# A change to a kernel

A Trainium2 kernel in Tile for eight cores. Each change is traced through the code before it is run; then its result is given, and at the end why.

## The inputs

From the reference program:

~~~python
D_MODEL = 2048
BATCH = 1
SEQ = 256
DEPTH = 1
HEAD_DIM = 128
N_HEADS_MOBA = D_MODEL // (2 * HEAD_DIM)
N_HEADS_FOX = D_MODEL // (2 * HEAD_DIM)
MOBA_WIDTH = N_HEADS_MOBA * HEAD_DIM
FOX_WIDTH = N_HEADS_FOX * HEAD_DIM
MOBA_BLOCK = 256
MOBA_TOPK = 3
MOBA_Q_CHUNK = 64
FOX_Q_BLOCK = 128
D_FF = 4 * D_MODEL
RMS_EPS = 1e-6
IN_WIDTHS = (MOBA_WIDTH, MOBA_WIDTH, MOBA_WIDTH,
             FOX_WIDTH, FOX_WIDTH, FOX_WIDTH,
             N_HEADS_FOX,
             D_MODEL, D_MODEL)
D_IN = sum(IN_WIDTHS)
kernel_name = "moba_fox_gated_hybrid_layer"
_drawn_inputs = setup_float32
def setup_float32(seed: int = 0) -> dict:
    key = jax.random.key(0)
    ks = jax.random.split(key, 11)
    f32 = jnp.float32
    def normal(k, shape, scale):
        return jax.random.normal(k, shape, f32) * scale
    return {
        "x": normal(ks[0], (BATCH, SEQ, D_MODEL), 1.0),
        "norm_mix_g": 1.0 + normal(ks[1], (D_MODEL,), 0.02),
        "w_in": normal(ks[2], (D_MODEL, D_IN), D_MODEL ** -0.5),
        "b_forget": 2.0 + normal(ks[3], (N_HEADS_FOX,), 0.5),
        "w_proj_a": normal(ks[4], (MOBA_WIDTH, D_MODEL), MOBA_WIDTH ** -0.5),
        "w_proj_b": normal(ks[5], (FOX_WIDTH, D_MODEL), FOX_WIDTH ** -0.5),
        "w_out": normal(ks[6], (D_MODEL, D_MODEL), D_MODEL ** -0.5),
        "norm_mlp_g": 1.0 + normal(ks[7], (D_MODEL,), 0.02),
        "w_up": normal(ks[8], (D_MODEL, D_FF), D_MODEL ** -0.5),
        "w_down": normal(ks[9], (D_FF, D_MODEL), D_FF ** -0.5),
        "norm_final_g": 1.0 + normal(ks[10], (D_MODEL,), 0.02),
    }
def setup_float32(seed=0):
    import zlib
    import numpy as np
    out = dict(_drawn_inputs(seed))
    spreads = {}
    factors = {'norm_mix_g': 5.752, 'norm_mlp_g': 3.209, 'norm_final_g': 2.87}
    for name, (base, spread) in spreads.items():
        noise = np.random.default_rng([zlib.crc32(name.encode()), seed]).standard_normal(out[name].shape)
        drawn = base * np.exp(spread * noise) if base else spread * noise
        out[name] = __import__('jax').numpy.asarray(drawn.astype(out[name].dtype))
    for name, factor in factors.items():
        out[name] = (out[name] * factor).astype(out[name].dtype)
    return out
def setup_inputs():
    return {k: jnp.asarray(v).astype(jnp.bfloat16) for k, v in setup_float32(0).items()}
~~~

## The kernel

This version passes the check below.

~~~python
import numpy as np
import ml_dtypes
from concourse import mybir, bass
BF = mybir.dt.bfloat16
F32 = mybir.dt.float32
F32R = mybir.dt.float32r
ALU = mybir.AluOpType
ACT = mybir.ActivationFunctionType
AX = mybir.AxisListType
D = 2048
KT = 16
EPS = 1e-6
SCALE = 128.0 ** -0.5
NEG = -1e30
ALL = ("core_a", "core_b", "hbm")
def input_shard_spec():
    return {
        "w_proj_a": (None, ALL),
        "w_proj_b": (None, ALL),
        "w_out": (None, ALL),
        "norm_mlp_g": (ALL,),
        "w_up": (None, ALL),
        "w_down": (ALL, None),
    }
def _consts():
    bf = ml_dtypes.bfloat16
    p = np.arange(128)
    base = np.zeros((128, 136), np.float32)
    base[p, 7 + (p % 16) * 8] = 1.0
    late = base.astype(bf)
    par = np.zeros((8, 4), np.float32)
    for c in range(8):
        if c < 4:
            par[c, 0] = 2.0 ** -(2 * c + 1)
            par[c, 1] = 2.0 ** -(2 * c + 2)
        else:
            par[c, 2] = -1.0
            par[c, 3] = -1.0
    return late, par
def kernel(tc, ins, outs):
    nc = tc.nc
    x = ins["x"]
    w_in = ins["w_in"]
    out = outs[0]
    late_np, par_np = _consts()
    late_d = nc.inline_tensor(late_np, name="c_late")
    par_d = nc.inline_tensor(par_np, name="c_par")
    V, S, T = nc.vector, nc.scalar, nc.tensor
    with (
        tc.sbuf_pool(name="w", bufs=1) as wp,
        tc.sbuf_pool(name="act", bufs=1) as ap,
        tc.sbuf_pool(name="tmp", bufs=2) as tp,
        tc.psum_pool(name="ps", bufs=8) as pp,
        tc.manual_schedule(engines={mybir.EngineType.PE, mybir.EngineType.DVE, mybir.EngineType.Activation, mybir.EngineType.SP}),
    ):
        def bank(name):
            return pp.tile([128, 512], F32, name=name, tag="ps")
        queued = []
        held = {}
        def wait_for(inst, name, why):
            tc.add_manual_dep(inst, name, mybir.DependencyInfo(mybir.DependencyClass.Sync, mybir.DependencyReason.DATA), reason=why)
        def mark(name, i):
            for inst in held.get(name, ()):
                wait_for(inst, i.ins.name, "exchange first")
        def load(dst, src, after=None, small=False):
            i = nc.sync.dma_start(out=dst, in_=src, allow_slow_non_contiguous=True)
            if small:
                return
            depth = 7 if len(queued) < 19 else 4
            if len(queued) >= depth:
                wait_for(i.ins, queued[-depth].name, "bounded load queue")
            if after:
                held.setdefault(after, []).append(i.ins)
            queued.append(i.ins)
        early = ap.tile([128, 384], BF, name="early")
        ones = ap.tile([128, 128], BF, name="ones")
        grpf = ap.tile([128, 128], F32, name="grpf")
        late = ap.tile([128, 136], BF, name="late")
        par = ap.tile([128, 4], F32, name="par")
        bfg = ap.tile([128, 2], BF, name="bfg")
        gst = ap.tile([128, 128], BF, name="gst")
        gcol = ap.tile([128, 3], BF, name="gcol")
        g3 = ap.tile([128, 256], BF, name="g3")
        x_sb = ap.tile([128, 2, D // 2], BF, name="x_sb")
        x_my = ap.tile([128, 2, 128], BF, name="x_my")
        x_own = ap.tile([128, 2, 256], BF, name="x_own")
        xT = ap.tile([128, 8, 256], BF, name="xT")
        xm_src = ap.tile([128, 276], BF, name="xm_src")
        xm_all = ap.tile([128, 8, 276], BF, name="xm_all")
        wq = wp.tile([128, KT, 770], BF, name="wq", tag="wA")
        wg = wp.tile([128, KT, 2, 256], BF, name="wg", tag="wB")
        wpa = wp.tile([128, 8, 256], BF, name="wpa")
        wpb = wp.tile([128, 8, 256], BF, name="wpb")
        wo = wp.tile([128, KT, 256], BF, name="wo")
        wu = wp.tile([128, KT, 1024], BF, name="wu")
        ident = early[:, 0:128]
        tri = early[:, 128:256]
        mask = early[:, 256:384]
        P = nc.gpsimd
        P.memset(ones[:], 1.0)
        P.affine_select(ident, ones[:], pattern=[[-1, 128]], compare_op=ALU.is_equal, fill=0.0, base=0, channel_multiplier=1)
        P.affine_select(tri, ones[:], pattern=[[1, 128]], compare_op=ALU.is_ge, fill=0.0, base=0, channel_multiplier=-1)
        P.memset(mask, 0.0)
        P.affine_select(mask, mask, pattern=[[-1, 128]], compare_op=ALU.is_ge, fill=NEG, base=0, channel_multiplier=1)
        g4 = grpf[:].rearrange("p (a b) -> p a b", b=8)
        P.affine_select(g4, ones[:].rearrange("p (a b) -> p a b", b=8), pattern=[[-8, 16], [0, 8]], compare_op=ALU.is_ge, fill=0.0,
                        base=0, channel_multiplier=1)
        P.affine_select(g4, g4, pattern=[[8, 16], [0, 8]], compare_op=ALU.is_ge, fill=0.0, base=7, channel_multiplier=-1)
        nc.scalar.preload_act_table_set("natural_log_exp_and_others")
        pid_act = nc.scalar.partition_id()
        warm = ap.tile([128, 256], BF, name="warm")
        V.memset(warm[:], 1.0)
        epsb = ap.tile([128, 1], F32, name="epsb")
        V.memset(epsb[:], EPS)
        pid_dve = nc.vector.partition_id()
        w3 = w_in[:, :].rearrange("(k p) n -> p k n", p=128)
        xv = x[0, :, :].rearrange("(h p) d -> p h d", p=128)
        def load_x(c):
            load(x_sb[:, :, c * 512:(c + 1) * 512], xv[:, :, c * 512:(c + 1) * 512])
        def load_w(c, js, after=None):
            ks = slice(4 * c, 4 * c + 4)
            for j in js:
                load(wq[:, ks, j * 256:(j + 1) * 256], w3[:, ks, bass.ds(qoff + j * 1024, 256)], after)
        load_x(0)
        load(gst[0:16, :], ins["norm_mix_g"][:].rearrange("(k p) -> k p", p=128), small=True)
        qoff_act = pid_act * 256 + (pid_act // 4) * 2048
        for j in range(2):
            nc.scalar.dma_start(out=wq[:, 0:4, j * 256:(j + 1) * 256], in_=w3[:, 0:4, bass.ds(qoff_act + j * 1024, 256)])
            if j == 0:
                nc.scalar.dma_start(out=x_my[:], in_=xv[:, :, bass.ds(pid_act * 128 + 1024, 128)])
        pid_sp = nc.sync.partition_id()
        qoff = pid_sp * 256 + (pid_sp // 4) * 2048
        load(gcol[:, 0:1], ins["norm_mix_g"][bass.ds(pid_sp * 128 + 1024, 128)].unsqueeze(1), small=True)
        load_x(1)
        load(xm_src[:, 260:276].rearrange("p (k n) -> p k n", n=8),
             w_in[bass.ds(pid_sp * 256, 256), 6144:6152].rearrange("(k p) n -> p k n", p=128), small=True)
        load_w(0, (2,))
        load_w(1, (0, 1))
        load_w(2, (0,))
        load_w(2, (1,), "xm_src")
        load_w(1, (2,))
        load_w(2, (2,))
        load(par[:], par_d[bass.ds(pid_sp, 1), :].broadcast_to([128, 4]), small=True)
        load(bfg[:], ins["b_forget"][bass.ds((pid_sp % 4) * 2, 2)].unsqueeze(0).broadcast_to([128, 2]), small=True)
        load_w(3, (1, 2, 0))
        for j in range(2):
            for c in range(4):
                ks = slice(c * 4, c * 4 + 4)
                load(wg[:, ks, j, :], w3[:, ks, bass.ds(pid_sp * 256 + 6152 + j * 2048, 256)])
        for wt, nm in ((wpa, "w_proj_a"), (wpb, "w_proj_b")):
            for c in range(2):
                ks = slice(c * 4, c * 4 + 4)
                load(wt[:, ks, :], ins[nm][:, :].rearrange("(k p) n -> p k n", p=128)[:, ks, :])
        load(gcol[:, 1:3], ins["norm_mlp_g"][:].rearrange("(k p) -> p k", p=128), small=True)
        load(x_own[:], xv[:, :, bass.ds(pid_sp * 256, 256)])
        for c in range(4):
            ks = slice(c * 4, c * 4 + 4)
            load(wo[:, ks, :], ins["w_out"][:, :].rearrange("(k p) n -> p k n", p=128)[:, ks, :],
                 after={0: "o_src0", 2: "o_src1"}.get(c))
        wu3 = ins["w_up"][:, :].rearrange("(r a p) n -> p a r n", a=2, p=128)
        wu4 = wu[:].rearrange("p (r a) n -> p a r n", a=2)
        for c in range(16):
            a, rs, fs = c % 4 // 2, slice(c % 2 * 4, c % 2 * 4 + 4), slice(c // 4 * 256, c // 4 * 256 + 256)
            load(wu4[:, a, rs, fs], wu3[:, a, rs, fs], after={0: "m_src0", 2: "m_src1", 3: "x2_src0", 4: "x2_src1"}.get(c))
        wd3 = ins["w_down"][:, :].rearrange("(k p) n -> p k n", p=128)
        wdA = wp.tile([128, 6, D], BF, name="wdA", tag="wA")
        wdB = wp.tile([128, 2, D], BF, name="wdB", tag="wB")
        wd = [wdA[:, f, :] for f in range(6)] + [wdB[:, f, :] for f in range(2)]
        for n in range(4):
            ns = slice(n * 512, n * 512 + 512)
            for c in range(0, 6, 2):
                load(wdA[:, c:c + 2, ns], wd3[:, c:c + 2, ns])
            load(wdB[:, :, ns], wd3[:, 6:8, ns])
        load(late[:], late_d[:, :], small=True)
        load(g3[:], ins["norm_final_g"][:].rearrange("(j c) -> j c", c=256).unsqueeze(0).broadcast_to([16, 8, 256]), small=True)
        groups = [list(range(8))]
        o_src = [ap.tile([128, 256], BF, name=f"o_src{h}") for h in range(2)]
        o_all = [ap.tile([128, 8, 256], BF, name=f"o_all{h}") for h in range(2)]
        m_src = [ap.tile([128, 256], BF, name=f"m_src{h}") for h in range(2)]
        m_all = ap.tile([128, 8, 256], BF, name="m_all")
        m_half = [ap.tile([128, 8, 128], BF, name=f"m_half{t}") for t in range(2)]
        x2_src = [ap.tile([128, 256], BF, name=f"x2_src{h}") for h in range(2)]
        x2_half = [[ap.tile([128, 8, 128], BF, name=f"x2_half{h}{t}") for t in range(2)] for h in range(2)]
        xr_src = [ap.tile([128, 256], BF, name=f"xr_src{h}") for h in range(2)]
        xr_own = [ap.tile([128, 256], BF, name=f"xr_own{h}") for h in range(2)]
        rs_src0 = ap.tile([128, D], BF, name="rsh_src")
        rs_own0 = ap.tile([128, 8, 256], BF, name="rsh_own")
        rs_src = [ap.tile([128, 512], BF, name=f"rs_src{n}") for n in range(4)]
        rs_own = [ap.tile([128, 512], BF, name=f"rs_own{n}") for n in range(4)]
        f_src = [ap.tile([128, 256], BF, name=f"f_src{h}") for h in range(2)]
        f_all = [ap.tile([128, 8, 256], BF, name=f"f_all{h}") for h in range(2)]
        shared = [xm_all] + o_all + [m_all] + m_half + x2_half[0] + x2_half[1] + xr_own + [rs_own0] + rs_own + f_all
        with (
            tc.collective(replica_groups=groups, shared_outs=[t[:] for t in shared], sems=22) as cc,
        ):
            sem_i = [0]
            def gather(dst, src):
                s = cc.sems[sem_i[0]]
                sem_i[0] += 1
                inc = cc.remote_dma_broadcast_einops(dst, src, remote_sem=s, repeat="R p f -> S p R f")
                cc.wait_inc(s, inc, acquire=[dst])
            def a2a(dst, src, pattern="R (S t) f -> S (R t) f"):
                s = cc.sems[sem_i[0]]
                sem_i[0] += 1
                inc = cc.remote_dma_broadcast_einops(dst, src, remote_sem=s, rearrange=pattern)
                cc.wait_inc(s, inc, acquire=[dst])
            wps = bank("wps")
            for _ in range(10):
                T.matmul(wps[:, 0:256], lhsT=warm[:, 0:128], rhs=warm[:], start=True, stop=True)
            gT = ap.tile([128, 16], F32, name="gT")
            def gain_cols():
                gps = bank("gps")
                gpsb = gps[:].bitcast(BF)
                T.transpose(gpsb[:, 0:16], gst[0:16, :], early[0:16, 0:16])
                V.tensor_copy(gT[:], gpsb[:, 0:16])
            def xt(kk):
                return xT[:, kk, :] if kk < 8 else xm_all[:, kk - 8, 0:256]
            q_ps, k_ps = bank("q_ps"), bank("k_ps")
            v_ps = [bank("v_ps0"), bank("v_ps1")]
            ss = ap.tile([128, 2, 2], F32, name="ss")
            def x_tiles(kk0):
                tps = bank("tps")
                tpsb = tps[:].bitcast(BF).rearrange("p (k t) -> p k t", t=256)
                for k in range(2):
                    for h in range(2):
                        T.transpose(tpsb[:, k, h * 128:(h + 1) * 128], x_sb[:, h, (kk0 + k) * 128:(kk0 + k + 1) * 128], ident)
                if kk0 == 0:
                    gain_cols()
                for k in range(2):
                    kk = kk0 + k
                    if kk0 % 4 == 0:
                        V.tensor_scalar_mul(xT[:, kk, :], tpsb[:, k, :], gT[:, kk:kk + 1])
                    else:
                        S.activation(xT[:, kk, :], tpsb[:, k, :], ACT.Copy, scale=gT[:, kk:kk + 1])
            def x_squares(c):
                for h in range(2):
                    sq = tp.tile([128, 512], BF, name="sq")
                    S.activation(sq[:], x_sb[:, h, c * 512:(c + 1) * 512], ACT.Square, accum_out=ss[:, h, c:c + 1])
            def x_chunk(c):
                x_tiles(4 * c)
                x_tiles(4 * c + 2)
                x_squares(c)
            def q_mm(kk, j):
                ps = (q_ps, k_ps)[j]
                for t in range(2):
                    o = j * 256 + t * 128
                    T.matmul(ps[:, t * 256:(t + 1) * 256], lhsT=wq[:, kk, o:o + 128], rhs=xt(kk),
                             start=kk == 0 and t == 0, stop=kk == KT - 1, skip_group_check=True)
            def v_mm(kk):
                w = 256 if kk < 4 else 258
                for h in range(2):
                    T.matmul(v_ps[h][:, 0:w], lhsT=xt(kk)[:, h * 128:(h + 1) * 128], rhs=wq[:, kk, 512:512 + w],
                             start=kk == 0, stop=kk == KT - 1, skip_group_check=True)
            def f_mm(kk):
                for h in range(2):
                    T.matmul(v_ps[h][:, 256:258], lhsT=xt(kk)[:, h * 128:(h + 1) * 128], rhs=wq[:, kk, 768:770],
                             start=False, stop=False, skip_group_check=True)
            def q_chunk(c):
                for j in range(2):
                    for i in range(4):
                        q_mm(4 * c + i, j)
                        if c == 2 and j == 0:
                            f_mm(i)
            def v_chunk(c):
                for kk in range(4 * c, 4 * c + 4):
                    v_mm(kk)
            ssm = ap.tile([128, 2], F32, name="ssm")
            gown = ap.tile([128, 1], F32, name="gown")
            gT2 = ap.tile([128, 2], F32, name="gT2")
            x_tiles(0)
            x_tiles(2)
            for j in range(2):
                for kk in range(4):
                    q_mm(kk, j)
                if j == 0:
                    mps = bank("mps")
                    mpsb = mps[:].bitcast(BF)
                    for h in range(2):
                        T.transpose(mpsb[:, h * 128:(h + 1) * 128], x_my[:, h, :], ident)
                    V.tensor_copy(gown[:], gcol[:, 0:1])
                    V.tensor_scalar_mul(xm_src[:, 0:256], mpsb[:, 0:256], gown[:])
                    for h in range(2):
                        sqm = tp.tile([128, 128], BF, name="sqm")
                        S.activation(sqm[:], x_my[:, h, :], ACT.Square, accum_out=ssm[:, h:h + 1])
                    V.tensor_copy(xm_src[:, 256:258], ssm[:])
                    mark("xm_src", V.tensor_tensor(xm_src[:, 258:260], ssm[:], xm_src[:, 256:258], ALU.subtract))
                    gather(xm_all[:], xm_src[:])
                    x_squares(0)
            x_chunk(1)
            v_chunk(0)
            q_chunk(1)
            rstd = ap.tile([128, 2], F32, name="rstd")
            sst = ap.tile([128, 2], F32, name="sst")
            ssr = ap.tile([128, 2], F32, name="ssr")
            V.tensor_reduce(sst[:], ss[:], axis=AX.X, op=ALU.add)
            wf = wq[:, :, 768:770]
            V.tensor_copy(wf.rearrange("p (r a) f -> p r a f", a=2),
                          xm_all[:, :, 260:276].rearrange("p r (a f) -> p r a f", f=8)[:, :, :, bass.ds(pid_dve % 4 * 2, 2)])
            V.tensor_reduce(ssr[:], xm_all[:, :, 256:260].rearrange("p r (a h) -> p h r a", a=2), axis=AX.XY, op=ALU.add)
            V.tensor_tensor(sst[:], sst[:], ssr[:], ALU.add)
            S.activation(rstd[:], sst[:], ACT.Ln, scale=1.0 / D, bias=epsb[:])
            S.activation(rstd[:], rstd[:], ACT.Exp, scale=-0.5)
            rq = ap.tile([128, 2], F32, name="rq")
            rqh = ap.tile([128, 2], BF, name="rqh")
            rql = ap.tile([128, 2], BF, name="rql")
            V.tensor_scalar_mul(rq[:], rstd[:], SCALE ** 0.5)
            V.tensor_scalar_mul(rqh[:], rstd[:], SCALE ** 0.5)
            V.tensor_tensor(rql[:], rq[:], rqh[:], ALU.subtract)
            q_chunk(2)
            v_chunk(1)
            v_chunk(2)
            r_ps = bank("r_ps")
            for h in range(2):
                for rx in (rqh, rql):
                    T.matmul(r_ps[:, h * 128:(h + 1) * 128], lhsT=rx[:, h:h + 1].broadcast_to([128, 128]), rhs=ident,
                             start=rx is rqh, stop=rx is rql)
            rbc = ap.tile([128, 256], F32, name="rbc")
            V.tensor_copy(rbc[:], r_ps[:, 0:256])
            for kk in range(12, 16):
                q_mm(kk, 1)
            v_chunk(3)
            for kk in range(12, 16):
                q_mm(kk, 0)
            tg = [[ap.tile([128, 256], F32, name=f"tg{h}{j}") for j in range(2)] for h in range(2)]
            g_ps = {}
            def gate_steps():
                for j, h in ((0, 0), (1, 0), (0, 1), (1, 1)):
                    ps = bank("g_ps")
                    g_ps[j, h] = ps
                    for t in range(2):
                        for kk in range(KT):
                            T.matmul(ps[:, t * 128:(t + 1) * 128], lhsT=wg[:, kk, j, t * 128:(t + 1) * 128],
                                     rhs=xt(kk)[:, h * 128:(h + 1) * 128], start=kk == 0, stop=kk == KT - 1)
                            yield
            steps = gate_steps()
            def fill(n):
                for _ in range(n):
                    next(steps, None)
            def gate_out(j, h):
                V.tensor_tensor(tg[h][j][:].rearrange("p (a b) -> p a b", b=128), g_ps[j, h][:, 0:256].rearrange("p (a b) -> p a b", b=128),
                                rbc[:, h * 128:(h + 1) * 128].unsqueeze(1).broadcast_to([128, 2, 128]), ALU.mult)
                S.activation(tg[h][j][:], tg[h][j][:], ACT.Tanh, scale=0.5 / SCALE ** 0.5)
            q4 = q_ps[:].rearrange("p (t h n) -> p t h n", t=2, h=2)
            k4 = k_ps[:].rearrange("p (t h n) -> p t h n", t=2, h=2)
            qT = ap.tile([128, 2, 2, 128], F32R, name="qT")
            kT = ap.tile([128, 2, 2, 128], F32R, name="kT")
            z = ap.tile([128, 2, 2], F32, name="z")
            za = ap.tile([128, 2, 2], F32, name="za")
            lt = ap.tile([128, 2, 2], F32, name="lt")
            lf = ap.tile([128, 2, 2], BF, name="lf")
            vt = ap.tile([128, 2, 256], BF, name="vt")
            slope = par[:, 0:2].unsqueeze(1).broadcast_to([128, 2, 2])
            for t in range(2):
                V.tensor_tensor(kT[:, t, :, :].rearrange("p a b -> p (a b)"), k_ps[:, t * 256:(t + 1) * 256], rbc[:], ALU.mult)
            for h in range(2):
                V.scalar_tensor_tensor(z[:, h, :], v_ps[h][:, 256:258], rstd[:, h:h + 1], bfg[:], ALU.mult, ALU.add)
            S.activation(za[:], z[:], ACT.Abs)
            S.activation(za[:], za[:], ACT.Exp, scale=-1.0)
            S.activation(za[:], za[:], ACT.Ln, bias=1.0)
            V.scalar_tensor_tensor(lt[:], z[:], 0.0, za[:], ALU.min, ALU.subtract)
            V.scalar_tensor_tensor(lf[:], lt[:], par[:, 2:3], slope, ALU.mult, ALU.add)
            for h in range(2):
                S.activation(qT[:, :, h, :], q4[:, :, h, :], ACT.Copy)
            s_ps = [bank("s_ps0"), bank("s_ps1")]
            s3 = [s_ps[0][:, 0:256].rearrange("p (h j) -> p h j", h=2), s_ps[1][:].rearrange("p (h j) -> p h j", h=2)]
            pr = [ap.tile([128, 2, 256], BF, name=f"pr{h}") for h in range(2)]
            pT = [ap.tile([128, 2, 2, 128], BF, name=f"pT{h}") for h in range(2)]
            def bcast(t, h, hd):
                return t[:, h, hd:hd + 1].broadcast_to([128, 128])
            c_ps = bank("c_ps")
            c4 = c_ps[:].rearrange("p (b h j) -> p b h j", b=2, h=2)
            mask2 = mask.unsqueeze(1).broadcast_to([128, 2, 128])
            nb0 = ap.tile([128, 2, 128], F32, name="nb0")
            nb1 = ap.tile([128, 2, 256], F32, name="nb1")
            def decays():
                for b in range(2):
                    for hd in range(2):
                        T.matmul(c4[:, b, hd, :], lhsT=bcast(lf, b, hd), rhs=tri, start=True, stop=True)
            def bias0():
                V.tensor_tensor(nb0[:], c4[:, 0, :, :], mask2, ALU.add)
                S.activation(nb1[:, :, 0:128], c4[:, 0, :, :], ACT.Copy)
            def bias1():
                for hd in range(2):
                    V.scalar_tensor_tensor(nb1[:, hd, 128:256], c4[:, 1, hd, :], nb1[:, hd, 127:128], mask, ALU.add, ALU.add)
            def scores(h):
                n = 128 * (h + 1)
                for hd in range(2):
                    T.matmul(s3[h][:, hd, 0:n], lhsT=qT[:, hd, h, :], rhs=kT[:, hd, 0:h + 1, :].rearrange("p a b -> p (a b)"),
                             start=True, stop=True)
            def softmax(h):
                n = 128 * (h + 1)
                lg = tp.tile([128, 2, 256], F32, name="lg")
                mx = tp.tile([128, 2], F32, name="mx")
                sm = tp.tile([128, 2], F32, name="sm")
                V.scalar_tensor_tensor(lg[:, :, 0:n], s3[h][:, :, 0:n], rq[:, h:h + 1], (nb0, nb1)[h][:], ALU.mult, ALU.add)
                V.tensor_reduce(mx[:], lg[:, :, 0:n], axis=AX.X, op=ALU.max, negate=True)
                for hd in range(2):
                    S.activation(pr[h][:, hd, 0:n], lg[:, hd, 0:n], ACT.Exp, bias=mx[:, hd:hd + 1], accum_out=sm[:, hd:hd + 1])
                return sm
            def normalize(h, sm):
                n = 128 * (h + 1)
                V.reciprocal(sm[:], sm[:])
                for hd in range(2):
                    V.tensor_scalar(pr[h][:, hd, 0:n], pr[h][:, hd, 0:n], sm[:, hd:hd + 1], 0.5, ALU.mult, ALU.mult)
            t_ps = {}
            def transp(h):
                t_ps[h] = bank("t_ps")
                tb = t_ps[h][:].bitcast(BF).rearrange("p (h j q) -> p h j q", h=2, q=128)
                for hd in range(2):
                    for j in range(h + 1):
                        T.transpose(tb[:, hd, j, :], pr[h][:, hd, j * 128:(j + 1) * 128], ident)
                if h == 0:
                    S.activation(pT[h][:, :, 0:1, :], tb[:, :, 0:1, :], ACT.Copy)
                else:
                    V.tensor_copy(pT[h][:], tb[:, :, 0:2, :])
            def pv(h):
                o_ps = bank("o_ps")
                for hd in range(2):
                    for j in range(h + 1):
                        T.matmul(o_ps[:, hd * 128:(hd + 1) * 128], lhsT=vt[:, j, hd * 128:(hd + 1) * 128], rhs=pT[h][:, hd, j, :],
                                 start=j == 0, stop=j == h)
                mark(f"o_src{h}", V.tensor_copy(o_src[h][:], o_ps[:, 0:256]))
                gather(o_all[h][:], o_src[h][:])
            def proj(h):
                p_ps = [[bank(f"p_ps{ab}{t}") for t in range(2)] for ab in range(2)]
                o4 = o_all[h][:].rearrange("p r (a b) -> p (r a) b", b=128)
                tt = [tp.tile([128, 256], F32, name=f"tt{ab}") for ab in range(2)]
                for t in range(2):
                    cs = slice(t * 128, (t + 1) * 128)
                    for ab in range(2):
                        wsb = wpa if ab == 0 else wpb
                        ps = p_ps[ab][t][:, 0:128]
                        for kk in range(8):
                            T.matmul(ps, lhsT=wsb[:, kk, cs], rhs=o4[:, ab * 8 + kk, :], start=kk == 0, stop=kk == 7)
                        V.scalar_tensor_tensor(tt[ab][:, cs], tg[h][ab][:, cs], 1.0, ps, ALU.add, ALU.mult)
                    last = V.tensor_tensor(m_src[h][:, cs], tt[0][:, cs], tt[1][:, cs], ALU.add)
                    if h == 1:
                        gather(m_half[t][:], m_src[h][:, cs])
                mark(f"m_src{h}", last)
                if h == 0:
                    gather(m_all[:], m_src[h][:])
            fill(10)
            decays()
            bias0()
            fill(7)
            scores(0)
            for h in range(2):
                S.activation(vt[:, h, :], v_ps[h][:, 0:256], ACT.Copy, scale=rstd[:, h:h + 1])
            sm0 = softmax(0)
            bias1()
            fill(6)
            scores(1)
            fill(21)
            normalize(0, sm0)
            transp(0)
            sm1 = softmax(1)
            fill(10)
            pv(0)
            normalize(1, sm1)
            fill(31)
            transp(1)
            gate_out(0, 0)
            fill(11)
            pv(1)
            gate_out(1, 0)
            fill(10)
            proj(0)
            gate_out(0, 1)
            fill(32)
            gate_out(1, 1)
            nc.scalar.preload_act_table_set("natural_log_exp_and_others")
            proj(1)
            V.tensor_copy(gT2[:], gcol[:, 1:3])
            x2r = [ap.tile([128, 2, 128], BF, name=f"x2r{h}") for h in range(2)]
            for h in range(2):
                m4 = m_all[:].rearrange("p r (a b) -> p r a b", b=128)
                w_ps = [bank("w_ps0"), bank("w_ps1")]
                for t in range(2):
                    wps = w_ps[t][:, 0:128]
                    T.matmul(wps, lhsT=x_own[:, h, t * 128:(t + 1) * 128], rhs=ident, start=True, stop=False)
                    for i in range(KT):
                        a, r = i // 8, i % 8
                        T.matmul(wps, lhsT=wo[:, 2 * r + a, t * 128:(t + 1) * 128],
                                 rhs=m4[:, r, a, :] if h == 0 else m_half[a][:, r, :], start=False, stop=i == KT - 1)
                    if t == 0:
                        S.activation(x2_src[h][:, 0:128], wps, ACT.Copy, scale=gT2[:, 0:1])
                    else:
                        mark(f"x2_src{h}", V.tensor_scalar_mul(x2_src[h][:, 128:256], wps, gT2[:, 1:2]))
                    gather(x2_half[h][t][:], x2_src[h][:, t * 128:(t + 1) * 128])
                S.activation(x2r[h][:, 0, :], w_ps[0][:, 0:128], ACT.Copy)
                V.tensor_copy(x2r[h][:, 1, :], w_ps[1][:, 0:128])
            xr_sem, xr_inc = cc.sems[sem_i[0]], []
            sem_i[0] += 1
            def own_rows(h):
                xt_ps = bank("xt_ps")
                xtb = xt_ps[:].bitcast(BF)
                for t in range(2):
                    T.transpose(xtb[:, t * 128:(t + 1) * 128], x2r[h][:, t, :], ident)
                V.tensor_copy(xr_src[h][:], xtb[:, 0:256])
                xr_inc.append(cc.remote_dma_broadcast_einops(xr_own[h][:], xr_src[h][:], remote_sem=xr_sem,
                                                             rearrange="R (S t) f -> S (t R) f"))
                if h == 1:
                    cc.wait_inc(xr_sem, sum(xr_inc), acquire=[t[:] for t in xr_own])
            own_rows(0)
            u = [ap.tile([128, 8, 128], BF, name=f"u{h}") for h in range(2)]
            h_ps = {}
            def up(fq, h, k0=0, k1=KT):
                if k0 == 0:
                    h_ps[fq, h] = bank("h_ps")
                ps = h_ps[fq, h]
                for i in range(k0, k1):
                    a, r = i // 8, i % 8
                    for f in range(2):
                        ff = fq * 2 + f
                        T.matmul(ps[:, f * 128:(f + 1) * 128], lhsT=wu[:, 2 * r + a, ff * 128:(ff + 1) * 128],
                                 rhs=x2_half[h][a][:, r, :],
                                 start=i == 0 and f == 0, stop=i == KT - 1, skip_group_check=True)
                if k1 == KT:
                    hr = tp.tile([128, 256], BF, name="hr")
                    S.activation(hr[:], ps[:, 0:256], ACT.Relu)
                    V.tensor_tensor(u[h][:, fq * 2:fq * 2 + 2, :].rearrange("p a b -> p (a b)"), hr[:], hr[:], ALU.mult)
            up(0, 0)
            own_rows(1)
            up(0, 1)
            for fq in range(1, 4):
                for h in range(2):
                    up(fq, h)
            xq = [ap.tile([128, 256], (F32, BF)[h], name=f"xq{h}") for h in range(2)]
            eq = ap.tile([128, 2], F32, name="eq")
            y_ps = bank("y_ps")
            def own_stats():
                sr = tp.tile([128, 2], F32, name="sr")
                for h in range(2):
                    sq = tp.tile([128, 256], BF, name="sq3")
                    S.activation(sq[:], xr_own[h][:], ACT.Square, accum_out=sr[:, h:h + 1])
                return sr
            def own_scale(sr):
                rr_ps = bank("rr_ps")
                T.matmul(rr_ps[:, 0:2], lhsT=grpf[:], rhs=sr[:], start=True, stop=True)
                q = tp.tile([128, 2], F32, name="q")
                V.tensor_scalar(q[:], rr_ps[:, 0:2], 1.0 / D, EPS, ALU.mult, ALU.add)
                V.scalar_tensor_tensor(eq[:], q[:], EPS, q[:], ALU.mult, ALU.mult)
                for h in range(2):
                    V.tensor_scalar_mul(xq[h][:], xr_own[h][:], q[:, h:h + 1])
            shared_sem, shared_inc = [], []
            def down(h, n, mid=None):
                if h == 1 and n == 3:
                    for lo, w in ((0, 256), (256, 128), (384, 128)):
                        d_ps = bank("d_ps")
                        o = n * 512 + lo
                        for ff in range(8):
                            T.matmul(d_ps[:, 0:w], lhsT=u[h][:, ff, :], rhs=wd[ff][:, o:o + w], start=ff == 0, stop=ff == 7)
                        cs = slice(lo, lo + w)
                        if lo < 384:
                            S.activation(rs_src[n][:, cs], d_ps[:, 0:w], ACT.Copy)
                        else:
                            mark("rs_last", V.tensor_copy(rs_src[n][:, cs], d_ps[:, 0:w]))
                        if lo != 256:
                            cs = slice(256 if lo else 0, 512 if lo else 256)
                            a2a(rs_own[n][:, cs], rs_src[n][:, cs])
                    return
                d_ps = bank("d_ps")
                for ff in range(8):
                    T.matmul(d_ps[:], lhsT=u[h][:, ff, :], rhs=wd[ff][:, n * 512:(n + 1) * 512], start=ff == 0, stop=ff == 7)
                    if mid and ff == 6:
                        mid()
                dst = rs_src[n][:] if h else rs_src0[:, n * 512:(n + 1) * 512]
                if n % 2:
                    S.activation(dst, d_ps[:], ACT.Copy)
                else:
                    V.tensor_copy(dst, d_ps[:])
                if h == 1:
                    if n == 0:
                        shared_inc.clear()
                        shared_sem.clear()
                        shared_sem.append(cc.sems[sem_i[0]])
                        sem_i[0] += 1
                    shared_inc.append(cc.remote_dma_broadcast_einops(rs_own[n][:], rs_src[n][:], remote_sem=shared_sem[0],
                                                                     rearrange="R (S t) f -> S (R t) f"))
                    if n == 1:
                        cc.wait_inc(shared_sem[0], sum(shared_inc), acquire=[rs_own[i][:] for i in (0, 1)])
                    if n == 2:
                        cc.wait_inc(shared_sem[0], sum(shared_inc), acquire=[rs_own[2][:], f_all[0][0:96]])
                        nc.sync.dma_start(out=ov0[0:96], in_=f_all[0][0:96])
                elif n == 3:
                    a2a(rs_own0[:], rs_src0[:].rearrange("p (j f) -> p j f", j=8), "R (S t) j f -> S (t j) R f")
            def reduce_rows(n):
                for i in range(2):
                    j = n * 2 + i
                    T.matmul(y_ps[:, 0:256], lhsT=late[:, 7 - j:135 - j], rhs=rs_own[n][:, i * 256:(i + 1) * 256],
                             start=j == 0, stop=j == 7)
                if n == 1:
                    T.matmul(y_ps[:, 0:256], lhsT=ident, rhs=xq[1][:], start=False, stop=False)
            def sum_rows():
                a4 = ap.tile([128, 4, 256], BF, name="a4")
                a2 = ap.tile([128, 2, 256], F32, name="a2")
                y0 = ap.tile([128, 256], F32, name="y0")
                V.tensor_tensor(a4[:], rs_own0[:, 0:4, :], rs_own0[:, 4:8, :], ALU.add)
                V.tensor_tensor(a2[:], a4[:, 0:2, :], a4[:, 2:4, :], ALU.add)
                V.tensor_tensor(y0[:], a2[:, 0, :], xq[0][:], ALU.add)
                V.tensor_tensor(y0[:], y0[:], a2[:, 1, :], ALU.add)
                return y0[:]
            def final_a(y):
                sq = tp.tile([128, 256], BF, name="sq4")
                ss_ = tp.tile([128, 1], F32, name="ss4")
                S.activation(sq[:], y, ACT.Square, accum_out=ss_[:])
                xg = tp.tile([128, 256], BF, name="xg")
                V.tensor_tensor(xg[:], y, g3[:], ALU.mult)
                return xg, ss_
            def final_b(h, xg, ss_):
                z_ps = bank("z_ps")
                T.matmul(z_ps[:, 0:1], lhsT=grpf[:], rhs=ss_[:], start=True, stop=True)
                r3 = tp.tile([128, 1], F32, name="r3")
                S.activation(r3[:], z_ps[:, 0:1], ACT.Ln, scale=1.0 / D, bias=eq[:, h:h + 1])
                S.activation(r3[:], r3[:], ACT.Exp, scale=-0.5)
                V.tensor_scalar_mul(f_src[h][:], xg[:], r3[:])
                ov = out[0, h * 128:(h + 1) * 128, :].rearrange("(r t) (j c) -> (t j) r c", t=16, j=8)
                if h == 0:
                    f_send()
                    return
                for i in range(4):
                    ps = slice(i * 32, (i + 1) * 32)
                    gather(f_all[h][ps], f_src[h][ps])
                for i in range(4):
                    ps = slice(i * 32, (i + 1) * 32)
                    (nc.sync if i % 2 == 0 else nc.scalar).dma_start(out=ov[ps], in_=f_all[h][ps])
            ov0 = out[0, 0:128, :].rearrange("(r t) (j c) -> (t j) r c", t=16, j=8)
            def f_send():
                shared_inc.clear()
                shared_sem.clear()
                shared_sem.append(cc.sems[sem_i[0]])
                sem_i[0] += 1
                for i in range(3):
                    ps = slice(i * 32, (i + 1) * 32)
                    shared_inc.append(cc.remote_dma_broadcast_einops(f_all[0][ps], f_src[0][ps], remote_sem=shared_sem[0],
                                                                     repeat="R p f -> S p R f"))
            sr = own_stats()
            down(0, 0)
            own_scale(sr)
            down(0, 1)
            down(0, 2)
            down(0, 3)
            down(1, 0)
            down(1, 1)
            fa0 = final_a(sum_rows())
            down(1, 2, mid=lambda: final_b(0, *fa0))
            down(1, 3)
            gather(f_all[0][96:128], f_src[0][96:128])
            nc.sync.dma_start(out=ov0[96:128], in_=f_all[0][96:128])
            for n in range(4):
                reduce_rows(n)
            final_b(1, *final_a(y_ps[:, 0:256]))
~~~

## The check

Each version is built for the chip and then run in the instruction-level simulator with its race detector on. The run must end, and the outputs must be finite and agree with the reference within bounds. A version can fail by a data race, a semaphore race, a deadlock, NaN or inf, wrong values, a read of memory that it has not written, or a refusal by the build. The simulator fills memory that was never written with NaN and refuses most reads of bytes that still belong to an earlier tile. Tile gives a tile its slot at its first write; tiles of one tag take their slots in the order in which the code first writes them, while other ready work may be reordered; a deadlock over slots is found when the kernel is built. The race detector takes semaphore waits and drains, with what follows from them, as order. Queue order serves between TensorE's matmuls and transposes, except in the row-tile case below; on another engine it does not order a compute instruction's write after an earlier compute instruction's read, whatever the distance. It also counts as data races, when nothing orders them, two engines on one PSUM bank and 32-partition quadrant, reads included; two matmuls from different row tiles of one tiling mode into one bank and quadrant; and two Pool instructions in which different Q7 cores both read or both write the same 16 partitions, the cores being counted from each operand's start partition. A wait on an engine's compute instruction covers its earlier compute instructions. Most reads of SBUF or PSUM bytes last written under another tensor's name are refused, padding included.

## Change 1, to the kernel above

~~~diff
--- before.py
+++ after.py
@@ -74,7 +74,7 @@
             queued.append(i.ins)
         early = ap.tile([128, 384], BF, name="early")
         ones = ap.tile([128, 128], BF, name="ones")
-        grpf = ap.tile([128, 128], F32, name="grpf")
+        grpf = ap.tile([128, 128], F32R, name="grpf")
         late = ap.tile([128, 136], BF, name="late")
         par = ap.tile([128, 4], F32, name="par")
         bfg = ap.tile([128, 2], BF, name="bfg")
@@ -442,22 +442,22 @@
             fill(10)
             decays()
             bias0()
-            fill(7)
+            fill(8)
             scores(0)
             for h in range(2):
                 S.activation(vt[:, h, :], v_ps[h][:, 0:256], ACT.Copy, scale=rstd[:, h:h + 1])
             sm0 = softmax(0)
             bias1()
-            fill(6)
+            fill(7)
             scores(1)
-            fill(21)
+            fill(27)
             normalize(0, sm0)
             transp(0)
             sm1 = softmax(1)
             fill(10)
             pv(0)
             normalize(1, sm1)
-            fill(31)
+            fill(32)
             transp(1)
             gate_out(0, 0)
             fill(11)
@@ -536,7 +536,7 @@
                 return sr
             def own_scale(sr):
                 rr_ps = bank("rr_ps")
-                T.matmul(rr_ps[:, 0:2], lhsT=grpf[:], rhs=sr[:], start=True, stop=True)
+                T.matmul(rr_ps[:, 0:2], lhsT=grpf[:], rhs=sr[:].bitcast(F32R), start=True, stop=True)
                 q = tp.tile([128, 2], F32, name="q")
                 V.tensor_scalar(q[:], rr_ps[:, 0:2], 1.0 / D, EPS, ALU.mult, ALU.add)
                 V.scalar_tensor_tensor(eq[:], q[:], EPS, q[:], ALU.mult, ALU.mult)
@@ -609,7 +609,7 @@
                 return xg, ss_
             def final_b(h, xg, ss_):
                 z_ps = bank("z_ps")
-                T.matmul(z_ps[:, 0:1], lhsT=grpf[:], rhs=ss_[:], start=True, stop=True)
+                T.matmul(z_ps[:, 0:1], lhsT=grpf[:], rhs=ss_[:].bitcast(F32R), start=True, stop=True)
                 r3 = tp.tile([128, 1], F32, name="r3")
                 S.activation(r3[:], z_ps[:, 0:1], ACT.Ln, scale=1.0 / D, bias=eq[:, h:h + 1])
                 S.activation(r3[:], r3[:], ACT.Exp, scale=-0.5)
~~~

### Trace

1. The diff in order.
- `grpf` goes from F32 to F32R: still [128,128], 512 bytes a partition.
- Fill counts 7, 6, 21, 31 become 8, 7, 27, 32. This moves gate matmuls on PE and the first writes of `g_ps` banks under tag `ps`.
- `own_scale`: rhs `sr` [128,2] is bitcast to F32R, into `rr_ps[:, 0:2]`.
- `final_b`: rhs `ss_` [128,1] is bitcast to F32R, into `z_ps[:, 0:1]`.

2. Cumulative fills. Old: 10, 17, 23, 44, 54, 85, 96, 106, 138. New: 10, 18, 25, 52, 62, 94, 105, 115, 147. `gate_steps` yields 4 x 32 = 128 times; `next(steps, None)` absorbs the excess.

3. Does each gate output follow its matmuls? `gate_out(0, 0)` needs 32 and comes at 94. `gate_out(1, 0)` needs 64 and comes at 105. `gate_out(0, 1)` needs 96 and comes at 115. `gate_out(1, 1)` needs 128 and comes at 147. Every `g_ps[j, h]` key exists and every bank is complete.

4. New bank order. A fresh `g_ps` begins at steps 1, 33, 65 and 97. Step 33 falls in `fill(27)` (26 to 52), step 65 in `fill(32)` (63 to 94). Step 97 now falls in `fill(11)` (95 to 105), before `pv(1)` and `gate_out(1, 0)`; formerly that fill ended at 96 and the fourth bank followed both.

5. Can this close a slot cycle among 8 banks? First writes run g00, c, s0, s1, g10, t0, o0, g01, t1, g11, o1. Eight before g11 is `c_ps`, last read by `bias1`, issued far earlier. Eight before o1 is `s_ps0`, read by `softmax(0)`. The first `proj(0)` banks, in write order p00, p10, p01, p11, fall on s1, g10, t0, o0; g10's reader `gate_out(1, 0)` stands before `proj(0)`. In `proj(1)` the four fall on g01, t1, g11, o1, all read by then. Slots close without a cycle.

6. At g11's first write the live accumulators are g10 and g01, with t1 at most awaiting its copy. Each tile owns one bank, so PE filling g11 meets no DVE or ACT reader of another tile. The gate groups use start on each 128-column half one after the other, and the first half is finished before the second start, so cleared bits lose nothing.

7. `grpf` writers: two Pool `affine_select` calls, the first from `ones` in BF, the second in place on `g4`. Contents are 0.0 and 1.0, exact in any rounding. All 128 columns are written under that name. The element size stays 4 bytes, so addresses stand.

8. `sr` and `ss_` writers: `accum_out=sr[:, h:h + 1]` and `accum_out=ss_[:]`, both into F32 tiles. The bytes are written under those names before the matmuls, and a bitcast renames nothing. Precision: a reduced mantissa on a mean square is far below bf16 output error, so values are not at risk.

9. Is the operand form legal? The only earlier F32R matmul is `scores`: `qT` and `kT` are declared F32R, so their producers write that dtype, and the moving width is 128 or 256. Here the stationary operand was likewise declared F32R, but the moving operands are produced as plain F32 and only relabelled. No printed line converts them to F32R.

10. A second departure is size: `ss_[:].bitcast(F32R)` moves one column into one PSUM column, an odd count, against even counts everywhere else F32R is used; `sr` moves two. The Trainium skill, in its tensor engine page, does not say whether a one-column or unrounded moving operand is accepted. Both points are builder matters, and they recur in `final_b` for h=0 and h=1.

11. Neighbours of those matmuls: `rr_ps` is read by DVE, `z_ps` by ACT, each after its own tile's write. No new wait or semaphore appears, and `sem_i` advances as before.

12. Weighing. Fills, slots, bits and values close. The riskiest new access is the F32R reading of F32-produced `ss_`, one column wide. Nothing printed closes it, and two operand checks could refuse it before any run. The forecast leans to a refusal by the build, with a pass close behind.

Verdict before the run: the build refuses it (chance of passing: 42 in 100).

### Result

The version passed the check.

## Why change 1 passed

A near version was refused by the build:

~~~text
ValueError: Not accumulating in float32! This might be a precision bug. Fix or silence `with nc.allow_low_precision(reason=...):`
~~~

From that version to this one:

~~~diff
--- before.py
+++ after.py
@@ -530,5 +530,5 @@
             y_ps = bank("y_ps")
             def own_stats():
-                sr = tp.tile([128, 2], F32R, name="sr")
+                sr = tp.tile([128, 2], F32, name="sr")
                 for h in range(2):
                     sq = tp.tile([128, 256], BF, name="sq3")
@@ -537,5 +537,5 @@
             def own_scale(sr):
                 rr_ps = bank("rr_ps")
-                T.matmul(rr_ps[:, 0:2], lhsT=grpf[:], rhs=sr[:], start=True, stop=True)
+                T.matmul(rr_ps[:, 0:2], lhsT=grpf[:], rhs=sr[:].bitcast(F32R), start=True, stop=True)
                 q = tp.tile([128, 2], F32, name="q")
                 V.tensor_scalar(q[:], rr_ps[:, 0:2], 1.0 / D, EPS, ALU.mult, ALU.add)
@@ -603,5 +603,5 @@
             def final_a(y):
                 sq = tp.tile([128, 256], BF, name="sq4")
-                ss_ = tp.tile([128, 1], F32R, name="ss4")
+                ss_ = tp.tile([128, 1], F32, name="ss4")
                 S.activation(sq[:], y, ACT.Square, accum_out=ss_[:])
                 xg = tp.tile([128, 256], BF, name="xg")
@@ -610,5 +610,5 @@
             def final_b(h, xg, ss_):
                 z_ps = bank("z_ps")
-                T.matmul(z_ps[:, 0:1], lhsT=grpf[:], rhs=ss_[:], start=True, stop=True)
+                T.matmul(z_ps[:, 0:1], lhsT=grpf[:], rhs=ss_[:].bitcast(F32R), start=True, stop=True)
                 r3 = tp.tile([128, 1], F32, name="r3")
                 S.activation(r3[:], z_ps[:, 0:1], ACT.Ln, scale=1.0 / D, bias=eq[:, h:h + 1])
~~~

The place most likely to break was the type of the two accumulator tiles that feed the converted matmuls. The statistics come from `accum_out=sr[:, h:h + 1]` and `accum_out=ss_[:]`. In the near version `sr` and `ss4` were declared F32R, and the build stopped with "Not accumulating in float32!". The only differing lines are those two declarations and the two matmul operands, so the builder's rule, known from the message, is that the `accum_out` of an `S.activation` must be float32 unless the check is silenced; F32R does not count. The message names no instruction, but only these two accumulator outputs changed type.

Here `sr` and `ss_` stay F32, and the type is changed only where TensorE reads: `rhs=sr[:].bitcast(F32R)` and `rhs=ss_[:].bitcast(F32R)`. The element size and the name stay the same, so the written bytes serve the read. `grpf` as F32R holds only zeros and ones, written by `affine_select`. The run shows that the one-column F32R matmul is accepted and that the values stay within bounds.

The larger fills move gate matmuls earlier; the only first write of a bank that changes its place in the order is that of the fourth gate bank, now ahead of `pv(1)`. Cumulative 94, 105, 115 and 147 stand before the four `gate_out` calls, which need 32, 64, 96 and 128, so each reads a finished bank.

On a chip. No chip run of this version is shown, and a pass in the simulator leaves that open.

The trace in hindsight. Step 12 went wrong. Steps 9 and 10 describe the operands correctly and leave their legality open; step 12 turned the two open points into operand checks and made them the forecast, though no printed line states such a rule.

Step 8 quoted `accum_out=ss_[:]` "into F32 tiles" but looked only at bytes and precision. It did not ask what the builder demands of an accumulator output. The near version's message shows that it wants float32 there, and `sr = tp.tile([128, 2], F32, name="sr")` beside a bitcast at the use answers exactly that. The F32 declaration was the protection, read in step 9 as the weakness.

In step 5 the conclusion stands, but its method of counting eight first writes back does not. By that count `t_ps` of `transp(1)` would take the bank of g00, whose reader `gate_out(0, 0)` stands on DVE behind the copy of that same `t_ps`, which would be a cycle; the step skipped this pair, and the kernel passes with this order before and after the change. Slots come from whichever banks are free, and by then `c_ps`, `s_ps0` and others have had their last read. Step 6 also leaves out g00, which may still await `gate_out(0, 0)` when g11 is first written; it owns its own bank, so the conclusion holds. The fill totals in step 2 recount correctly.

To carry over. When a matmul operand is moved to F32R, check the declared type of each tile written by the `accum_out` of an `S.activation`: the builder wants float32 there unless the check is silenced, and a bitcast at the matmul's read leaves that intact.
